# A change to a kernel

A Trainium2 kernel in raw Bass. Each change is traced through the code before it is run; then its result is given, and at the end why.

## The inputs

From the reference program:

~~~python
D_MODEL = 1024
BATCH = 1
SEQ = 256
DEPTH = 1
GRID_W = 64
CTX_LEN = 256
HEAD_DIM = 64
ROPE_THETA = 10000.0
NORM_EPS = 1e-6
Q_BLOCK = 128
DIFF_HEADS = 4
DIFF_V_DIM = 2 * HEAD_DIM
DIFF_WIDTH = DIFF_HEADS * DIFF_V_DIM
GQA_Q_HEADS = 8
GQA_KV_HEADS = 2
GQA_GROUP = GQA_Q_HEADS // GQA_KV_HEADS
GQA_WIDTH = GQA_Q_HEADS * HEAD_DIM
MIX_WIDTH = DIFF_WIDTH + GQA_WIDTH
GQA_KV_WIDTH = GQA_KV_HEADS * HEAD_DIM
IN_COLS = 3 * DIFF_WIDTH + GQA_WIDTH + 2 * GQA_KV_WIDTH
_IN_SPLITS = (DIFF_WIDTH, 2 * DIFF_WIDTH, 3 * DIFF_WIDTH,
              3 * DIFF_WIDTH + GQA_WIDTH, 3 * DIFF_WIDTH + GQA_WIDTH + GQA_KV_WIDTH)
PEER_HEADS = 8
PEER_N_KEYS = 128
PEER_N_EXPERTS = PEER_N_KEYS * PEER_N_KEYS
PEER_QUERY_DIM = 256
PEER_HALF = PEER_QUERY_DIM // 2
PEER_TOPK = 16
PEER_CHUNK = 128
CONV_WIDTH = 512
CONV_K = 31
HGRN_HEADS = 4
HGRN_DK = 128
HGRN_DV = 128
HGRN_KW = HGRN_HEADS * HGRN_DK
HGRN_VW = HGRN_HEADS * HGRN_DV
CHUNK = 64
MEM_LEN = 256
XA_HEADS = 4
TOP_K = 2
def setup_inputs(seed=0):
    out = dict(first_inputs(seed))
    for name, value in second_inputs(seed + 1).items():
        if name != "x":
            out[name + "_2"] = value
    return out
def setup_inputs(seed=0):
    import zlib
    import numpy as np
    out = dict(_drawn_inputs(seed))
    spreads = {}
    factors = {'norm1_g': 5.014,
     'norm2_g': 5.535,
     'diff_lq1': 8.0,
     'diff_subln_g': 2.946,
     'gqa_q_norm_g': 8.0,
     'gqa_k_norm_g': 8.0,
     'norm_mix_g_2': 3.256,
     'conv_ln_g_2': 25.837,
     'conv_ln_b_2': 28.834,
     'hgrn_onorm_g_2': 7.222,
     'norm_xa_g_2': 8.0,
     'norm_mem_g_2': 4.026,
     'router_group_b_2': 64.0,
     'router_expert_b_2': 29.304,
     'final_norm_g_2': 7.861,
     'diff_lq2': 2.9,
     'conv_b_2': 8.0,
     'norm_ffn_g_2': 8.0,
     'router_group_w_2': 2.99,
     'router_expert_w_2': 2.887,
     'moe_w_gate_2': 2.777}
    for name, (base, spread) in spreads.items():
        noise = np.random.default_rng([zlib.crc32(name.encode()), seed]).standard_normal(out[name].shape)
        drawn = base * np.exp(spread * noise) if base else spread * noise
        out[name] = jnp.asarray(drawn.astype(out[name].dtype))
    for name, factor in factors.items():
        out[name] = (out[name] * factor).astype(out[name].dtype)
    return out
~~~

## The kernel

This version passes the check below. Parts that the changes do not touch are left out, as marked.

~~~python
import math
from contextlib import ExitStack
import numpy as np
import concourse.bass as bass
from concourse import mybir
F32 = mybir.dt.float32
F32R = mybir.dt.float32r
U32 = mybir.dt.uint32
I32 = mybir.dt.int32
ALU = mybir.AluOpType
ACT = mybir.ActivationFunctionType
AX = mybir.AxisListType.X
P = 128
D = 1024
KT = D // P
T = 256
TT = T // P
# ... lines 18 to 84 left out
for _n, _w in (("ident", 128), ("iota", 128), ("ones", 128), ("before", 128), ("halves", 128), ("swap", 128),
# ... lines 86 to 98 left out
FAMILIES = {
    "vector_marks": (("cs_zeroed", 1), ("eps_ready", 1), ("ones_ready", 1), ("sq1_summed", 2), ("picks_ready", 1), ("lprod_ready", 1), ("gs1_ready", 1), ("gk_normed", 1), ("rest_taken", 1), ("mod_taken", 1), ("od_normed", 1), ("pair_ident_ready", 1), ("od1_normed", 1), ("memn_ready", 1), ("fg2_ready", 1), ("fg_mix_ready", 1), ("lbd_ready", 1), ("h3_lo_ready", 1), ("f_ready", 1), ("kk_ready", 1), ("conv_ready", 1), ("conv_centred", 1), ("conv_normed", 1), ("router_scaled", 1), ("bias5_ready", 1), ("logitT_ready", 1), ("chosen_ready", 1),),
    "scalar_marks": (("cs_ready", 1), ("mod_rows_taken", 4), ("lam_exp", 1), ("h3_hi_ready", 1), ("lb_ready", 1), ("logf_ready", 1), ("ms2_taken", 1), ("cross_ready", 1), ("exp5_ready", 1),),
    "tensor_marks": (("mod1_ready", 1), ("lam_sums", 1), ("cross_mm", 1), ("logits_mm", 1), ("logits_turned", 1), ("places_mm", 1),),
# ... lines 103 to 106 left out
    "exponentials_ready": (("exp_ready", 32), ("xexp_ready", 4)),
    "squares_ready": (("sq1_ready", 2), ("sqg_ready", 5), ("sqo_ready", 1), ("sq2_ready", 8), ("sqo1_ready", 1), ("sq2b_ready", 1), ("sqm_ready", 1), ("sqx_ready", 8), ("sqh_ready", 2), ("sqc_ready", 1), ("sqn_ready", 8), ("part5_ready", 2), ("ss5_ready", 1)),
# ... lines 109 to 115 stand in the diff
}
FAMILY, BASE = {}, {}
# ... lines 118 to 122 left out
def base(name):
    return BASE[name]
def build(nc, t):
    ctx = ExitStack()
    with ctx:
# ... lines 128 to 133 left out
        def S(name):
            name = FAMILY.get(name, name)
            if name not in sems:
                sems[name] = ctx.enter_context(nc.semaphore(name))
            return sems[name]
        def three(ap, n):
            return ap.rearrange("p (a b) -> p a b", a=n)
# ... lines 141 to 147 left out
        X = sb("X", KT * T)
        H = sb("H", KT * T)
# ... lines 150 to 152 left out
        small, work = misc[:, 0:2300], misc[:, 2300:6396]
        bank = [ctx.enter_context(nc.psum_tensor(f"bank{i}", [P, 512], F32)) for i in range(8)]
# ... lines 155 to 160 left out
        def area(start, cols):
            return big[:, start:start + cols]
        ident, ones, halves, swap = cst("ident"), cst("ones"), cst("halves"), cst("swap")
        Xv, Hv = three(X[:], KT), three(H[:], KT)
# ... lines 165 to 230 left out
        gathered = [area(18432 + 2 * UNIT * i, 2 * UNIT) for i in range(GATHERS)]
        ring_parts, big_parts = (
# ... lines 233 to 239 stand in the diff
        eps2 = small[:, 659:660]
        up = area(0, 4 * (CONV_K - 1 + T)).rearrange("p (c t) -> p c t", c=4)
# ... lines 242 to 261 left out
        first_parts = [nc.alloc_sbuf_tensor_at(f"first{i}_parts", [P, cols], F32R, offset=place_of[where] + 4 * a).ap()
# ... lines 263 to 283 left out
        xmx, xnmx, xrs, xri = (small[:, 1532 + 8 * i:1540 + 8 * i] for i in range(4))
        w_exp = [area(20480, 12288), area(8192, 12288)]
# ... lines 286 to 292 stand in the diff
        ffn_g = work[:, 0:1024]
        hg = three(area(4096, 1024), KT)
        hg_spent = area(4096, 1024)
        y_hi, y_lo = (big_parts[:, a:a + 1024] for a in (6144, 5120))
        sel, selw = three(area(7168, 256), TT), three(area(7424, 256), TT)
        selT = big_parts[:, 7680:7936]
        w_slot = small[:, 136:137]
        silu, hid = small[:, 140:652], small[:, 652:1164]
        hidT = three(small[:, 1164:1676], 4)
        fin_g = const[:, 256:1280]
        x5 = three(work[:, 2048:4096], TT)
        chosen, weight, place = (three(small[:, 1700 + 64 * i:1764 + 64 * i], TT) for i in range(3))
        r_w = three(small[:, 1892:2180], KT)
# ... lines 306 to 315 left out
        most, rnd = rr[:, 20:21], rr[:, 21:22]
        rounds = rr[:, 22:23].bitcast(I32)
        ss5, ri5 = rr[:, 24:26], rr[:, 26:28]
# ... lines 319 to 321 left out
        fin_part = rr[:, 32:36]
# ... lines 323 to 372 left out
        def _(sp):
# ... lines 374 to 421 left out
            for m in range(RING, PAIRS2):
# ... lines 423 to 431 left out
                if m == 32:
                    sp.dma_start(ffn_g, t["ffn_g"].broadcast_to([P, D])).then_inc(S("router_in"), 16)
                if m == 12:
                    sp.dma_start(r_w.rearrange("p k n -> p (k n)"), t["router_w"]).then_inc(S("router_in"), 16)
# ... lines 436 to 457 left out
            sp.wait_ge(S("h_tok_ready"), base("h_tok_ready") + 3)
# ... lines 459 to 468 left out
            sp.wait_ge(S("places_mm"), base("places_mm") + 1)
            sp.dma_start(fin_g, t["final_g"].broadcast_to([P, D])).then_inc(S("final_in"), 16)
# ... lines 471 to 478 left out
            with sp.If(n > 1):
                with sp.Fori(1, n) as r:
                    with sp.Fori(0, 3) as i:
                        for f in range(PHASES):
                            load_again(r * 16 + i * PHASES + f, i * PHASES + f, f)
# ... lines 484 to 489 stand in the diff
        def _(pool):
# ... lines 491 to 504 left out
        def _(act):
            chain = [0]
            def link(ins):
                chain[0] += 1
                ins.then_inc(S("act_own"), 1)
                act.wait_ge(S("act_own"), chain[0])
            act.wait_ge(S("c_in"), 16)
            act.wait_ge(S("cs_zeroed"), base("cs_zeroed") + 1)
            act.activation(cs32[:, :, 0:2], three(cT, KT), ACT.Silu).then_inc(S("cs_ready"), 1)
# ... lines 514 to 518 left out
            act.activation(sq[:, :, T:2 * T], Xv, ACT.Square).then_inc(S("sq1_ready"), 1)
            act.wait_ge(S("ctx_in"), 16)
            act.activation(sq[:, :, 0:T], ctxT, ACT.Square).then_inc(S("sq1_ready"), 1)
            act.wait_ge(S("ss1_ready"), base("ss1_ready") + 1)
            act.wait_ge(S("eps_ready"), base("eps_ready") + 1)
            act.activation(rs1, bank[6][:], ACT.Sqrt, scale=1.0 / D, bias=eps).then_inc(S("std1_ready"), 1)
            for n in range(4):
                first_done(act, "mod", 4 * n + 3)
                act.activation(mod_rows[:, n * 512:(n + 1) * 512], bank[n][:], ACT.Copy).then_inc(S("mod_rows_taken"), 1)
# ... lines 528 to 536 left out
            for half in range(2):
                c = slice(4 * half, 4 * half + 4)
                act.activation(hAll_hi[:, c, :], hAll[:, c, :], ACT.Copy).then_inc(S("hAll_hi_ready"), 1)
            def lead_in(m):
# ... lines 541 to 545 left out
                act.activation(high_of(m), split_unit(m), ACT.Copy).then_inc(S("in_hi_ready"), 1)
# ... lines 547 to 550 left out
            for n, (what, i) in enumerate(W_IN_UNITS):
# ... lines 552 to 555 left out
                if what == "gq":
                    act.activation(sq[:, 2 + i // 2, (i % 2) * T:(i % 2 + 1) * T], src, ACT.Square).then_inc(S("sqg_ready"), 1)
                    act.activation(dst[what](i), src, ACT.Copy, scale=v("gq_g")).then_inc(S("win_taken"), 1)
                else:
                    act.activation(dst[what](i), src, ACT.Copy).then_inc(S("win_taken"), 1)
                for m in LEAD_AT.get(n, ()):
                    lead_in(m)
                if (what, i) == ("gk", 0):
                    act.wait_ge(S("win_taken"), n + 1)
                    act.activation(sq[:, 0, :], gkT, ACT.Square).then_inc(S("sqg_ready"), 1)
# ... lines 566 to 573 left out
                if n == 13:
                    act.wait_ge(S("rest_summed"), 1)
                    act.activation(rest_rows, bank[7][:], ACT.Copy).then_inc(S("rest_rows_taken"), 1)
# ... lines 577 to 580 left out
            def exps(i):
                slot = P_slot(i)
                for r in range(2):
# ... lines 584 to 587 left out
                    act.activation(Pb[:, slot, r, :], bank[score_bank(i, r)][:], ACT.Exp, scale=score_scale(i, r),
                                   bias=nmx[:, c:c + 1], accum_out=rsum[:, c:c + 1]).then_inc(S("exp_ready"), 1)
# ... lines 590 to 650 left out
            def gate_exp(s):
                act.wait_ge(S("best_ready"), s + 1)
                act.activation(gate[:, s % 2, :], best[:, s % 2, :], ACT.Exp, bias=gmax[:, s % 2:s % 2 + 1],
                               accum_out=gsum[:, s % 2:s % 2 + 1]).then_inc(S("gate_exp"), 1)
# ... lines 655 to 802 left out
            for lev in range(LEVELS + 2):
# ... lines 804 to 806 left out
                if lev == 0:
# ... lines 808 to 810 left out
                    act.activation(rs2n[:, P:T], bank[6][:, 0:P], ACT.Copy).then_inc(S("ms2_taken"), 1)
# ... lines 812 to 818 left out
            act.activation(cross, three(bank[7][:], 4), ACT.Copy).then_inc(S("cross_ready"), 1)
            for n in range(2):
# ... lines 821 to 823 left out
                act.activation(sqh[:, 2 * n:2 * n + 2, :].rearrange("p h t -> p (h t)"), bank[6 + n][:], ACT.Square).then_inc(S("sqh_ready"), 1)
            act.wait_ge(S("conv_centred"), base("conv_centred") + 1)
            act.activation(sqc, cv, ACT.Square).then_inc(S("sqc_ready"), 1)
            take2([("gr", 4)])
            act.wait_ge(S("varc_ready"), base("varc_ready") + 1)
            act.activation(rstdc, bank[5][:, 0:T], ACT.Sqrt, scale=1.0 / CC, bias=eps).then_inc(S("stdc_ready"), 1)
            for n in range(2):
                act.wait_ge(S("ssh_ready"), base("ssh_ready") + n + 1)
                act.activation(rsh[:, n * 512:(n + 1) * 512], bank[6 + n][:], ACT.Sqrt, scale=1.0 / P, bias=eps).then_inc(S("stdh_ready"), 1)
            act.wait_ge(S("ms2_taken"), base("ms2_taken") + 1)
            act.activation(rs2n, rs2n, ACT.Sqrt, scale=1.0 / D, bias=eps).then_inc(S("std2n_ready"), 1)
            take2([("gr", 5)])
            act.wait_ge(S("conv_normed"), base("conv_normed") + 1)
            for i in range(4):
                act.activation(cv[:, i, :], cv[:, i, :], ACT.Silu, scale=v("conv_ln_g", i), bias=v("conv_ln_b", i)).then_inc(S("conv_act"), 1)
            act.wait_ge(S("conv_act"), 4)
            act.activation(cv_hi, cv, ACT.Copy).then_inc(S("cv_hi_ready"), 1)
            take2([("gr", i) for i in (6, 7)])
            for n in range(2):
                act.wait_ge(S("och_normed"), 2 * n + 2)
                act.activation(och_hi[:, 2 * n:2 * n + 2, :], och[:, 2 * n:2 * n + 2, :], ACT.Copy).then_inc(S("och_hi_ready"), 1)
# ... lines 845 to 847 left out
            for i in range(4):
                lead2(22 + i)
                act.wait_ge(S("merged"), i + 1)
                act.activation(mix_hi[:, 2 * i:2 * i + 2, :], gcs[:, 2 * i:2 * i + 2, :], ACT.Copy).then_inc(S("mix_hi_ready"), 1)
            for k in range(KT):
                if k < KT - 1:
                    lead2(26 + k)
                act.wait_ge(S("x3_ready"), base("x3_ready") + k + 1)
                act.activation(sqn[:, k, :], Xv[:, k, :], ACT.Square).then_inc(S("sqn_ready"), 1)
                act.activation(h_hi[:, k, :], Xv[:, k, :], ACT.Copy, scale=v("norm_xa_g", k)).then_inc(S("h4_hi_ready"), 1)
# ... lines 858 to 860 left out
            act.activation(rsn, bank[6][:, 0:T], ACT.Sqrt, scale=1.0 / D, bias=eps).then_inc(S("stdn_ready"), 1)
# ... lines 862 to 868 left out
            def take_xPT(h):
                act.wait_ge(S("xPT_mm"), h + 1)
                act.activation(xPT[:, h, :, :].rearrange("p k q -> p (k q)"), bank[6 + h % 2][:], ACT.Copy).then_inc(S("xPT_ready"), 1)
# ... lines 872 to 875 left out
            def take_values(h):
                act.wait_ge(S("xpv_ready"), base("xpv_ready") + h + 1)
                act.activation(h_hi[:, 2 * h:2 * h + 2, :], three(second_bank("xq", 4 + h)[:], 2), ACT.Copy).then_inc(S("xo_hi_ready"), 1)
# ... lines 879 to 894 left out
                lead2(m)
            def take_turned(half, sums):
# ... lines 897 to 909 stand in the diff
            for tt in range(TT):
# ... lines 911 to 917 stand in the diff
            act.wait_ge(S("rounds_ready"), 1)
# ... lines 919 to 935 stand in the diff
                    silu_of(r * 16 + i)
                    take_gathered(r * 16 + i + 1)
                    take_y(r * 16 + i)
                silu_of(r * 16 + 15)
# ... lines 940 to 958 stand in the diff
            at = [0]
# ... lines 960 to 1624 left out
                    pe.wait_ge(S("xo_lo_ready"), base("xo_lo_ready") + i + 1)
                project_split([("xo", i)], h_hi, h_lo, ("xo_hi_ready", base("xo_hi_ready") + 4), ("xo_lo_ready", base("xo_lo_ready") + 4))
# ... lines 1627 to 1641 stand in the diff
            for i in range(1, 7):
                outputs(i)
                turn_tokens(i - 1)
            for k in range(6):
                route(k)
            outputs(7)
# ... lines 1648 to 1681 stand in the diff
            gather(0)
            pe.wait_ge(S("rounds_ready"), 1)
            n = pe.value_load(rounds[0:1, :], min_val=1, max_val=4)
            def both(out, slots, weights, k, n):
                for a in range(2):
                    c = slice(a * CAP, (a + 1) * CAP)
                    last = nc.tensor.matmul(out[c, :], slots[:, c], weights[a], start=(k == 0), stop=(k == n - 1))
                return last
# ... lines 1690 to 1694 left out
            def gate_up(q, r, m, f):
                pe.wait_ge(S("hg_ready"), q + 1)
                for g in range(4):
# ... lines 1698 to 1722 stand in the diff
                for g in range(4, 6):
                    places = [three(x, 2) for x in landed(r, m, f, g)]
                    for b in range(2):
                        if g == 4 and not last_pair:
# ... lines 1727 to 1733 stand in the diff
                gate_up(q, r, m, f)
                scatter(q - 1)
# ... lines 1736 to 1738 left out
            with pe.Fori(0, n) as r:
# ... lines 1740 to 1749 left out
                pe.wait_ge(S("selT_ready"), q0 + 15)
# ... lines 1751 to 1754 left out
                pe.wait_ge(S("selT_ready"), q0 + 16)
                for b in range(2):
# ... lines 1757 to 1765 stand in the diff
        @block.vector
        def _(dve):
            chain = [0]
            def link(ins):
                chain[0] += 1
                ins.then_inc(S("dve_own"), 1)
                dve.wait_ge(S("dve_own"), chain[0])
# ... lines 1773 to 1776 left out
            for side in (1, 0):
                dve.wait_ge(S("sq1_ready"), base("sq1_ready") + 2 - side)
                a = slice(side * T, (side + 1) * T)
                dve.reduce_sum(sq_sum[:, a], sq[:, :, a].rearrange("p k t -> p t k"), AX).then_inc(S("sq1_summed"), 1)
            dve.wait_ge(S("const_in"), 16)
            dve.reduce_sum(group_sum, ident.rearrange("p (j m) -> p m j", j=4)[:, 0:2, :], AX)
            dve.tensor_copy(group_pick, ident.rearrange("p (j m) -> p m j", j=4)[:, 0, :]).then_inc(S("picks_ready"), 1)
# ... lines 1784 to 1786 left out
            link(dve.reciprocal(rs1, rs1))
# ... lines 1788 to 1791 left out
            link(dve.tensor_tensor(hAll[:, :, T:2 * T], Xv, wide(rs1[:, T:2 * T], KT), ALU.mult))
            dve.wait_ge(S("mod1_ready"), base("mod1_ready") + 1)
            link(dve.tensor_tensor(mod3[:, 0:16, :], three(bank[7][:, 0:32], 16), each(v("b_mod", 0, 16), 2), ALU.add))
# ... lines 1795 to 1799 left out
            for k in range(KT):
                dve.tensor_scalar(hAll[:, k, T:2 * T], hAll[:, k, T:2 * T], gs_x[:, k:k + 1], mod3[:, k, 0:1],
                                  ALU.mult, ALU.add).then_inc(S("h_x_ready"), 1)
# ... lines 1803 to 1822 left out
            def rope(x, n):
# ... lines 1824 to 1831 left out
                dve.tensor_tensor(x, rt[:, 0, 0:n, :], rt[:, 1, 0:n, :], ALU.add).then_inc(S("rope_done"), 1)
                dve.wait_ge(S("rope_done"), i + 1)
            def rest_in(m):
                dve.wait_ge(S("in_hi_ready"), m + 1)
                dve.tensor_tensor(split_unit(m, ring_parts), split_unit(m), high_of(m), ALU.subtract).then_inc(S("in_lo_ready"), 1)
            for n in range(3):
                mod_pair()
                if n in (0, 1):
                    c = slice(4 * n, 4 * n + 4)
                    dve.wait_ge(S("hAll_hi_ready"), n + 1)
                    dve.tensor_tensor(hAll_lo[n], hAll[:, c, :], hAll_hi[:, c, :], ALU.subtract).then_inc(S("hAll_lo_ready"), 1)
# ... lines 1843 to 1983 left out
            def dot(b):
# ... lines 1985 to 1988 left out
                dve.scalar_tensor_tensor(u, u, 1.0, x_pairs[b // (BLOCKS // 2)][:, b % 2, :], ALU.mult, ALU.mult,
                                         accum_out=dots[:, b % 32:b % 32 + 1]).then_inc(S("dot_ready"), 1)
# ... lines 1991 to 2183 left out
            dve.tensor_tensor(cv, cv, wide(mean, 4), ALU.subtract).then_inc(S("conv_centred"), 1)
# ... lines 2185 to 2190 left out
            for n in range(2):
# ... lines 2192 to 2197 left out
                if n == 0:
                    dve.wait_ge(S("cv_hi_ready"), base("cv_hi_ready") + 1)
                    dve.tensor_tensor(cv_lo, cv, cv_hi, ALU.subtract).then_inc(S("cv_lo_ready"), 1)
            for n in range(2):
                dve.wait_ge(S("och_hi_ready"), base("och_hi_ready") + n + 1)
                dve.tensor_tensor(och_lo[:, 2 * n:2 * n + 2, :], och[:, 2 * n:2 * n + 2, :], och_hi[:, 2 * n:2 * n + 2, :],
                                  ALU.subtract).then_inc(S("och_lo_ready"), 1)
            dve.wait_ge(S("std2n_ready"), base("std2n_ready") + 1)
            link(dve.reciprocal(rs2n, rs2n))
            def mix_rest(i):
                dve.wait_ge(S("mix_hi_ready"), base("mix_hi_ready") + i + 1)
                dve.tensor_tensor(mix_lo[:, 2 * i:2 * i + 2, :], gcs[:, 2 * i:2 * i + 2, :], mix_hi[:, 2 * i:2 * i + 2, :],
                                  ALU.subtract).then_inc(S("mix_lo_ready"), 1)
            for i in range(4):
# ... lines 2212 to 2214 left out
                for k in (2 * i, 2 * i + 1):
                    dve.scalar_tensor_tensor(Xv[:, k, :], Xv[:, k, :], v("final_norm_g", k), rs2n, ALU.mult, ALU.mult).then_inc(S("x2n_ready"), 1)
            for i in range(4):
# ... lines 2218 to 2220 left out
                dve.tensor_tensor(gcs[:, 2 * i:2 * i + 2, :], gcs[:, 2 * i:2 * i + 2, :], grs[:, 2 * i:2 * i + 2, :], ALU.add).then_inc(S("merged"), 1)
# ... lines 2222 to 2225 left out
            dve.wait_ge(S("x2n_ready"), base("x2n_ready") + KT)
            dve.wait_ge(S("router_in"), 32)
            dve.tensor_tensor(r_w, r_w, each(v("norm_ffn_g", 0, 8), 36), ALU.mult).then_inc(S("router_scaled"), 1)
            for i in range(8):
                second_done(dve, "mix", i)
                dve.tensor_tensor(Xv[:, i, :], second_bank("mix", i)[:, 0:T], Xv[:, i, :], ALU.add).then_inc(S("x3_ready"), 1)
                dve.wait_ge(S("h4_hi_ready"), base("h4_hi_ready") + i + 1)
                dve.wait_ge(S("x3_ready"), base("x3_ready") + i + 1)
                dve.scalar_tensor_tensor(h_lo[:, i, :], Xv[:, i, :], v("norm_xa_g", i), h_hi[:, i, :], ALU.mult, ALU.subtract).then_inc(S("h4_lo_ready"), 1)
# ... lines 2235 to 2249 left out
            def x_normalise(h):
                c = slice(2 * h, 2 * h + 2)
                dve.wait_ge(S("xexp_ready"), base("xexp_ready") + h + 1)
                link(dve.reciprocal(xri[:, c], xrs[:, c]))
                dve.tensor_tensor(xP[:, h, :, :], xP[:, h, :, :], each(xri[:, c], T), ALU.mult).then_inc(S("xP_ready"), 1)
            def values_rest(h):
                dve.wait_ge(S("xo_hi_ready"), base("xo_hi_ready") + h + 1)
                dve.tensor_tensor(h_lo[:, 2 * h:2 * h + 2, :], three(second_bank("xq", 4 + h)[:], 2), h_hi[:, 2 * h:2 * h + 2, :],
                                  ALU.subtract).then_inc(S("xo_lo_ready"), 1)
# ... lines 2259 to 2274 left out
            for i in range(8):
                second_done(dve, "xo", i)
                dve.tensor_tensor(Xv[:, i, :], second_bank("xo", i)[:, 0:T], Xv[:, i, :], ALU.add).then_inc(S("x4_ready"), 1)
                if i < 6:
                    rest2(42 + i)
# ... lines 2280 to 2307 stand in the diff
                ins = dve.max(gm8[:, tt, :], g8[:, tt, :])
            link(ins)
            for tt in range(TT):
                dve.max_index(gi8[:, tt, :], gm8[:, tt, :], g8[:, tt, :])
            link(dve.tensor_tensor(gex, logit[:, :, 0:GROUPS], gm8[:, :, 0:1].broadcast_to([P, TT, GROUPS]), ALU.subtract))
# ... lines 2313 to 2318 left out
            for tt in range(TT):
                ins = dve.reduce_sum(i8[:, tt, :], prod[:, tt, :, :].rearrange("p g e -> p e g"), AX)
# ... lines 2321 to 2327 left out
            dve.tensor_tensor(e21.unsqueeze(2), em8[:, :, 1:2], em8[:, :, 0:1], ALU.subtract).then_inc(S("shifted5"), 1)
            link(dve.tensor_copy(eif, ei8[:, :, 0:2]))
            dve.scalar_tensor_tensor(eid, gif.broadcast_to([P, TT, TOP_K]), float(PER_GROUP), eif, ALU.mult, ALU.add).then_inc(S("eid_ready"), 1)
            dve.wait_ge(S("eid_ready"), 1)
            oh, ohw, picked = (three(scr[:, a:a + 64], TT) for a in (0, 72, 184))
            for tt in range(TT):
                dve.tensor_scalar(chosen[:, tt, :], cst("iota")[:, 0:EXPERTS], eid[:, tt, 0:1], None, ALU.is_equal)
                ins = dve.tensor_scalar(oh[:, tt, :], cst("iota")[:, 0:EXPERTS], eid[:, tt, 1:2], None, ALU.is_equal)
            link(ins)
            dve.tensor_tensor(chosen, chosen, oh, ALU.add).then_inc(S("chosen_ready"), 1)
            dve.tensor_scalar(cmp4, cst("iota")[:, 0:4], float(CAP), None, ALU.mult)
            dve.wait_ge(S("chosen_ready"), base("chosen_ready") + 1)
# ... lines 2340 to 2349 stand in the diff
                    for a in range(2):
                        e = slice(2 * p + a, 2 * p + a + 1) if isinstance(p, int) else bass.ds(p * 2 + a, 1)
                        ins = nc.vector.tensor_scalar(out[:, tt, a * CAP:(a + 1) * CAP], iota_cap, place[:, tt, e], scale[:, tt, e],
# ... lines 2353 to 2359 stand in the diff
            dve.wait_ge(S("exp5_ready"), base("exp5_ready") + 1)
            link(dve.reduce_sum(gsm, gex, AX))
            link(dve.scalar_tensor_tensor(den, e21, 1.0, gsm, ALU.add, ALU.mult))
            link(dve.reciprocal(w12[:, :, 0], den))
# ... lines 2364 to 2368 left out
            link(dve.tensor_tensor(weight, weight, ohw, ALU.add))
# ... lines 2370 to 2374 left out
            def middle(q, p, moved=None):
                one_hot(selw, weight, p).then_inc(S("selw_ready"), 1)
                if moved is not None:
                    dve.wait_ge(S("selw_ready"), q + 1)
                    nc.vector.tensor_scalar(place, place, -float(CAP), None, ALU.add).then_inc(S("place_moved"), 1)
                    dve.wait_ge(S("place_moved"), moved)
# ... lines 2381 to 2416 stand in the diff
        a = a.T
        return np.ascontiguousarray(a.reshape(-1, P, a.shape[1]).transpose(1, 0, 2)).reshape(P, -1)
# ... lines 2419 to 2439 left out
    for n, k in (("lam_q", "q"), ("lam_k", "k")):
        vec[n] = np.zeros((P, 2), np.float32)
# ... lines 2442 to 2447 left out
    first = {"mod": tiles(g["w_mod"][0]), "dq": w_in[0:4], "dk": w_in[4:8], "dv": w_in[8:12], "gq": tiles(gq),
# ... lines 2449 to 2454 left out
    o["first"][15:17] = tiles(g["w_in"][0][:, 1024:1536], 2 * P)
# ... lines 2456 to 2494 left out
        half = 1 << lev
# ... lines 2496 to 2514 left out
~~~

## The check

Each version is built for the chip and then run in the instruction-level simulator with its race detector on. The run must end, and the outputs must be finite and agree with the reference within bounds. A version can fail by a data race, a semaphore race, a deadlock, NaN or inf, wrong values, a read of memory that it has not written, or a refusal by the build. The simulator fills memory that was never written with NaN and refuses most reads of bytes that still belong to an earlier tile.

## Change 1, to the kernel above

~~~diff
--- before.py
+++ after.py
@@ -109,7 +109,7 @@
     "deviation_ready": (("std1_ready", 1), ("stdg_ready", 2), ("stdo_ready", 1), ("std2_ready", 1), ("stdo1_ready", 1), ("std2b_ready", 1), ("stdm_ready", 1), ("stdx_ready", 1), ("stdc_ready", 1), ("stdh_ready", 2), ("std2n_ready", 1), ("stdn_ready", 1), ("std5_ready", 2), ("part5_scaled", 2), ("std6_ready", 2)),
     "sums_ready": (("ss1_ready", 1), ("ssg_ready", 2), ("sso_ready", 1), ("ss2_ready", 1), ("sso1_ready", 1), ("ss2b_ready", 1), ("ssm_ready", 1), ("ssx_ready", 1), ("ms2_ready", 1), ("meanc_ready", 1), ("varc_ready", 1), ("ssh_ready", 2), ("ssn_ready", 1)),
     "h_ready": (("h_x_ready", 8), ("H3_ready", 8), ("xq_taken", 8), ("h_tok_ready", 3)),
-    "x_ready": (("x1_ready", 16), ("x2_ready", 8), ("x2n_ready", 8), ("x3_ready", 8), ("x4_ready", 8), ("x5_ready", 4)),
+    "x_ready": (("x1_ready", 16), ("x2_ready", 8), ("x2n_ready", 8), ("x3_ready", 8), ("x4_ready", 8), ("x5_ready", 5)),
     "high_parts_ready": (("cv_hi_ready", 1), ("och_hi_ready", 2), ("mix_hi_ready", 4), ("h4_hi_ready", 8), ("xo_hi_ready", 4)),
     "low_parts_ready": (("cv_lo_ready", 1), ("och_lo_ready", 2), ("mix_lo_ready", 4), ("h4_lo_ready", 8), ("xo_lo_ready", 4)),
     "vectors_in": (("mem_in", 16), ("masks_in", 16), ("final_in", 16)),
@@ -233,7 +233,6 @@
             nc.alloc_sbuf_tensor_at(f"{name}_parts", [P, cols], F32R, offset=place_of[name]).ap()
             for name, cols in (("ring", RING * 2 * UNIT), ("big", P * T)))
         fg2, gain2 = three(misc[:, 700:1724], KT), small[:, 668:676]
-        zeros = small[:, 136:648]
         sqx0, sqx1 = three(H[:, UNIT:2 * UNIT], KT), three(area(18432, UNIT), KT)
         rsx = area(13440, 256)
         rs2n = area(18048, 256)
@@ -286,7 +285,7 @@
         slot_at = [[w[:, 2048 * s:2048 * (s + 1)] for w in w_exp] for s in range(6)]
         slot_at += [[ring[:, 4096 * a + 2048 * s:4096 * a + 2048 * (s + 1)] for a in range(2)] for s in range(2)]
         slot_at += [[H[:], work[:, 2048:4096]], [X[:], work[:, 0:2048]]]
-        h_tok, x_tok = three(area(0, 2048), TT), three(area(2048, 2048), TT)
+        h_tok = three(area(0, 2048), TT)
         x_turned = [bank[b][:] for b in range(4, 8)]
         junk5 = three(area(4096, 2048), 4)
         logitT = area(6144, 256)
@@ -484,6 +483,7 @@
                     load_again(r * 16 + 15, 15, 0)
             for tt in range(TT):
                 sp.wait_ge(S("out_ready"), tt + 1)
+                sp.wait_ge(S("out_scaled"), tt + 1)
                 sp.dma_start(t["out"][tt * P:(tt + 1) * P, :], x5[:, tt, :]).then_inc(S("out_written"), 16)
             sp.wait_ge(S("out_written"), 16 * TT)
         @block.gpsimd
@@ -897,13 +897,7 @@
                 act.wait_ge(S("x_turned"), half + 1)
                 for tt in range(TT):
                     act.activation(junk5[:, 2 * half + tt, :], x_turned[2 * tt + half], ACT.Square, accum_out=sums[:, tt:tt + 1]).then_inc(S("ss5_tok"), 1)
-            def copy_turned(half):
-                if half == 1:
-                    act.wait_ge(S("h_tok_ready"), base("h_tok_ready") + 2)
-                for tt in range(TT):
-                    act.activation(x_tok[:, tt, half * 512:(half + 1) * 512], x_turned[2 * tt + half], ACT.Copy).then_inc(S("x_tok_ready"), 1)
             take_turned(0, first5)
-            copy_turned(0)
             act.activation(spare5[:, 0:1], eps, ACT.Sqrt)
             take_turned(1, second5)
             act.wait_ge(S("bias5_ready"), base("bias5_ready") + 1)
@@ -911,7 +905,6 @@
                 act.wait_ge(S("ss5_tok"), 3 + tt)
                 act.activation(ss5[:, tt:tt + 1], second5[:, tt:tt + 1], ACT.Sqrt, scale=1.0 / D, bias=bias5[:, tt:tt + 1]).then_inc(S("std5_ready"), 1)
             act.activation(spare5[:, 1:2], eps, ACT.Exp)
-            copy_turned(1)
             act.wait_ge(S("shifted5"), 2)
             act.activation(gex, gex, ACT.Exp)
             act.activation(e21, e21, ACT.Exp).then_inc(S("exp5_ready"), 1)
@@ -919,17 +912,17 @@
             n = act.value_load(rounds[0:1, :], min_val=1, max_val=4)
             def silu_of(q):
                 act.wait_ge(S("gate_mm"), q + 1)
-                nc.scalar.activation(silu, bank[4][:], ACT.Silu).then_inc(S("silu_ready"), 1)
+                nc.scalar.activation(silu, bank[0][:], ACT.Silu).then_inc(S("silu_ready"), 1)
             def take_gathered(q):
                 for b in range(2):
                     act.wait_ge(S(("gather_half", "gather_mm")[b]), q + 1)
-                    nc.scalar.activation(hg[:, 4 * b:4 * b + 4, :].rearrange("p k n -> p (k n)"), bank[6 + b][:], ACT.Copy).then_inc(
+                    nc.scalar.activation(hg[:, 4 * b:4 * b + 4, :].rearrange("p k n -> p (k n)"), bank[2 + b][:], ACT.Copy).then_inc(
                         S(("hg_half", "hg_ready")[b]), 1)
             def take_y(q):
                 act.wait_ge(S("down_mm"), q + 1)
                 act.wait_ge(S("selT_ready"), q + 1)
                 for b in range(2):
-                    nc.scalar.activation(y_hi[:, 512 * b:512 * (b + 1)], bank[6 + b][:], ACT.Copy, scale=w_slot).then_inc(S("y_hi_ready"), 1)
+                    nc.scalar.activation(y_hi[:, 512 * b:512 * (b + 1)], bank[2 + b][:], ACT.Copy, scale=w_slot).then_inc(S("y_hi_ready"), 1)
             with act.Fori(0, n) as r:
                 take_gathered(r * 16)
                 with act.Fori(0, EXPERTS // 2 - 1) as i:
@@ -940,19 +933,22 @@
                 take_y(r * 16 + 15)
             act.activation(fin_part[:, 2:3], eps, ACT.Sqrt)
             for tt in range(TT):
-                act.wait_ge(S("x5_ready"), base("x5_ready") + tt + 1)
-                act.activation(hg_spent[:, tt * 512:(tt + 1) * 512], x5[:, tt, 0:512], ACT.Square, accum_out=fin_part[:, tt:tt + 1]).then_inc(S("part5_ready"), 1)
+                act.wait_ge(S("round_done0"), n)
+                act.activation(hg_spent[:, tt * 512:(tt + 1) * 512], bank[4 + 2 * tt][:], ACT.Square, accum_out=fin_part[:, tt:tt + 1]).then_inc(S("part5_ready"), 1)
                 act.wait_ge(S("part5_ready"), base("part5_ready") + tt + 1)
                 act.activation(fin_part[:, tt:tt + 1], fin_part[:, tt:tt + 1], ACT.Identity, scale=1.0 / D, bias=eps).then_inc(S("part5_scaled"), 1)
             for tt in range(TT):
                 if tt == 0:
                     act.wait_ge(S("ss5_first"), 1)
                 else:
-                    act.wait_ge(S("x5_ready"), base("x5_ready") + tt + 3)
-                    act.activation(hg_spent[:, tt * 512:(tt + 1) * 512], x5[:, tt, 512:1024], ACT.Square, accum_out=ss5[:, tt:tt + 1]).then_inc(S("ss5_ready"), 1)
+                    act.wait_ge(S("round_done1"), n)
+                    act.activation(hg_spent[:, tt * 512:(tt + 1) * 512], bank[5 + 2 * tt][:], ACT.Square, accum_out=ss5[:, tt:tt + 1]).then_inc(S("ss5_ready"), 1)
                     act.wait_ge(S("ss5_ready"), base("ss5_ready") + 1)
                 act.wait_ge(S("part5_scaled"), base("part5_scaled") + tt + 1)
                 act.activation(ss5[:, tt:tt + 1], ss5[:, tt:tt + 1], ACT.Sqrt, scale=1.0 / D, bias=fin_part[:, tt:tt + 1]).then_inc(S("std6_ready"), 1)
+            for tt in range(TT):
+                act.wait_ge(S("x5_ready"), base("x5_ready") + 4 + tt)
+                act.activation(x5[:, tt, 0:512], x5[:, tt, 0:512], ACT.Copy, scale=ri5[:, tt:tt + 1]).then_inc(S("out_scaled"), 1)
         @block.tensor
         def _(pe):
             pair = [0]
@@ -1627,15 +1623,14 @@
             def turn_tokens(k):
                 pe.wait_ge(S("x4_ready"), base("x4_ready") + k + 1)
                 for tt in range(TT):
-                    last = nc.tensor.transpose(bank[4 + 2 * tt + k // 4][:, (k % 4) * P:(k % 4 + 1) * P], Xv[:, k, tt * P:(tt + 1) * P], ident)
+                    last = nc.tensor.matmul(bank[4 + 2 * tt + k // 4][:, (k % 4) * P:(k % 4 + 1) * P], Xv[:, k, tt * P:(tt + 1) * P], ident,
+                                            start=(k % 4 == 0), stop=(k % 4 == 3), skip_group_check=True)
                 if k % 4 == 3:
                     last.then_inc(S("x_turned"), 1)
             def route(k):
                 if k == 0:
-                    pe.wait_ge(S("x_tok_ready"), 2)
-                    pe.wait_ge(S("h_tok_ready"), base("h_tok_ready") + 1)
                     pe.wait_ge(S("router_scaled"), base("router_scaled") + 1)
-                last = nc.tensor.matmul(bank[4][0:36, 0:T], r_w[:, k, :], Xv[:, k, :], start=(k == 0), stop=(k == KT - 1))
+                last = nc.tensor.matmul(bank[0][0:36, 0:T], r_w[:, k, :], Xv[:, k, :], start=(k == 0), stop=(k == KT - 1))
                 if k == KT - 1:
                     last.then_inc(S("logits_mm"), 1)
             outputs(0)
@@ -1648,34 +1643,23 @@
             for k in (6, 7):
                 turn_tokens(k)
                 route(k)
-            def add_zeros(b, first=False):
-                nc.tensor.matmul(bank[b][:], zeros[:, 0:P], zeros, start=first, stop=False, skip_group_check=True)
-            pe.wait_ge(S("zeros5_ready"), 1)
-            for b in range(4):
-                add_zeros(b, first=True)
-                if b == 0:
-                    pe.wait_ge(S("logitT_ready"), base("logitT_ready") + 1)
-                    for tt in range(TT):
-                        last = nc.tensor.transpose(bank[6][:, 36 * tt:36 * tt + 36], logitT[0:36, tt * P:(tt + 1) * P], ident[0:36, 0:36])
-                    last.then_inc(S("logits_turned"), 1)
-            add_zeros(0)
-            add_zeros(1)
+            pe.wait_ge(S("logitT_ready"), base("logitT_ready") + 1)
+            for tt in range(TT):
+                last = nc.tensor.transpose(bank[2][:, 36 * tt:36 * tt + 36], logitT[0:36, tt * P:(tt + 1) * P], ident[0:36, 0:36])
+            last.then_inc(S("logits_turned"), 1)
             pe.wait_ge(S("chosen_ready"), base("chosen_ready") + 1)
             before = cst("before")
-            nc.tensor.matmul(bank[4][:, 0:32], before, chosen[:, 0, :], start=True, stop=True)
-            nc.tensor.matmul(bank[4][:, 32:64], ones, chosen[:, 0, :], start=True, stop=False)
-            nc.tensor.matmul(bank[4][:, 32:64], before, chosen[:, 1, :], start=False, stop=True)
-            nc.tensor.matmul(bank[4][:, 64:96], ones, chosen[:, 0, :], start=True, stop=False)
-            nc.tensor.matmul(bank[4][:, 64:96], ones, chosen[:, 1, :], start=False, stop=True).then_inc(S("places_mm"), 1)
-            add_zeros(2)
-            add_zeros(3)
+            nc.tensor.matmul(bank[0][:, 0:32], before, chosen[:, 0, :], start=True, stop=True)
+            nc.tensor.matmul(bank[0][:, 32:64], ones, chosen[:, 0, :], start=True, stop=False)
+            nc.tensor.matmul(bank[0][:, 32:64], before, chosen[:, 1, :], start=False, stop=True)
+            nc.tensor.matmul(bank[0][:, 64:96], ones, chosen[:, 0, :], start=True, stop=False)
+            nc.tensor.matmul(bank[0][:, 64:96], ones, chosen[:, 1, :], start=False, stop=True).then_inc(S("places_mm"), 1)
             pe.wait_ge(S("h_tok_ready"), base("h_tok_ready") + 3)
-            pe.wait_ge(S("x_tok_ready"), 4)
             def gather(q):
                 pe.wait_ge(S("sel_ready"), q + 1)
                 for k in range(KT):
                     for tt in range(TT):
-                        last = nc.tensor.matmul(bank[6 + k // 4][:, (k % 4) * P:(k % 4 + 1) * P], h_tok[:, tt, k * P:(k + 1) * P],
+                        last = nc.tensor.matmul(bank[2 + k // 4][:, (k % 4) * P:(k % 4 + 1) * P], h_tok[:, tt, k * P:(k + 1) * P],
                                                 sel[:, tt, :], start=(tt == 0), stop=(tt == TT - 1))
                     if k % 4 == 3:
                         last.then_inc(S(("gather_half", "gather_mm")[k // 4]), 1)
@@ -1698,25 +1682,25 @@
                     places = [three(x, 4) for x in landed(r, m, f, g)]
                     for k in range(4):
                         n = 4 * (g % 2) + k
-                        last = both(bank[4 + g // 2], hg[:, n, :], [x[:, k, :] for x in places], n, KT)
+                        last = both(bank[g // 2], hg[:, n, :], [x[:, k, :] for x in places], n, KT)
                     last.then_inc(S(("gate_half", "gate_mm", "up_half", "up_mm")[g]), 1)
             def scatter(q):
                 pe.wait_ge(S("y_lo_ready"), q * 2 + 2)
                 for tt in range(TT):
                     for b in range(2):
                         c = slice(512 * b, 512 * (b + 1))
-                        nc.tensor.matmul(bank[2 * tt + b][:], selT[:, tt * P:(tt + 1) * P], y_hi[:, c],
+                        nc.tensor.matmul(bank[4 + 2 * tt + b][:], selT[:, tt * P:(tt + 1) * P], y_hi[:, c],
                                          start=False, stop=False, skip_group_check=True)
-                        nc.tensor.matmul(bank[2 * tt + b][:], selT[:, tt * P:(tt + 1) * P], y_lo[:, c],
+                        nc.tensor.matmul(bank[4 + 2 * tt + b][:], selT[:, tt * P:(tt + 1) * P], y_lo[:, c],
                                          start=False, stop=False, skip_group_check=True)
             def turn(q):
                 pe.wait_ge(S("hid_ready"), q + 1)
                 for k in range(4):
-                    last = nc.tensor.transpose(bank[4][:, k * P:(k + 1) * P], hid[:, k * P:(k + 1) * P], ident)
+                    last = nc.tensor.transpose(bank[0][:, k * P:(k + 1) * P], hid[:, k * P:(k + 1) * P], ident)
                 last.then_inc(S("turn_mm"), 1)
                 pe.wait_ge(S("selw_ready"), q + 1)
                 for tt in range(TT):
-                    last = nc.tensor.transpose(bank[5][:, tt * P:(tt + 1) * P], selw[:, tt, :], ident)
+                    last = nc.tensor.transpose(bank[1][:, tt * P:(tt + 1) * P], selw[:, tt, :], ident)
                 last.then_inc(S("selT_mm"), 1)
             def down(q, r, m, f, last_pair=False):
                 pe.wait_ge(S("hidT_ready"), q + 1)
@@ -1727,7 +1711,7 @@
                             pe.wait_ge(S(("hg_half", "hg_ready")[b]), q + 2)
                         for k in range(2):
                             n = 2 * (g - 4) + k
-                            last = both(bank[6 + b], hidT[:, n, :], [w[:, k, 512 * b:512 * (b + 1)] for w in places], n, 4)
+                            last = both(bank[2 + b], hidT[:, n, :], [w[:, k, 512 * b:512 * (b + 1)] for w in places], n, 4)
                     last.then_inc(S(("down_half", "down_mm")[g - 4]), 1)
             def expert_pair(q, r, m, f):
                 pe.wait_ge(S("selT_ready"), q)
@@ -1757,9 +1741,9 @@
                     c = slice(512 * b, 512 * (b + 1))
                     pe.wait_ge(S("y_lo_ready"), q0 * 2 + (31 + b))
                     for tt in range(TT):
-                        nc.tensor.matmul(bank[2 * tt + b][:], selT[:, tt * P:(tt + 1) * P], y_hi[:, c],
+                        nc.tensor.matmul(bank[4 + 2 * tt + b][:], selT[:, tt * P:(tt + 1) * P], y_hi[:, c],
                                          start=False, stop=False, skip_group_check=True)
-                        last = nc.tensor.matmul(bank[2 * tt + b][:], selT[:, tt * P:(tt + 1) * P], y_lo[:, c],
+                        last = nc.tensor.matmul(bank[4 + 2 * tt + b][:], selT[:, tt * P:(tt + 1) * P], y_lo[:, c],
                                                 start=False, stop=True, skip_group_check=True)
                     last.then_inc(S(f"round_done{b}"), 1)
                 gather(q0 + 16)
@@ -2280,28 +2264,26 @@
                 if i == 7:
                     dve.memset(g8, -3.0e38)
                 if i == 5:
-                    dve.wait_ge(S("x_tok_ready"), 2)
+                    dve.wait_ge(S("ss5_tok"), 2)
                     dve.wait_ge(S("router_in"), 48)
                     for tt in range(TT):
                         ins = dve.tensor_tensor(h_tok[:, tt, 0:512], x_turned[2 * tt], ffn_g[:, 0:512], ALU.mult)
                     ins.then_inc(S("h_tok_ready"), 1)
-                if i == 1:
-                    dve.memset(zeros, 0.0).then_inc(S("zeros5_ready"), 1)
                 if i == 6:
                     dve.wait_ge(S("ss5_tok"), 2)
                     dve.tensor_scalar(bias5, first5, 1.0 / D, EPS, ALU.mult, ALU.add).then_inc(S("bias5_ready"), 1)
             dve.wait_ge(S("logits_mm"), base("logits_mm") + 1)
-            dve.tensor_copy(logitT[0:36, :], bank[4][0:36, 0:T]).then_inc(S("logitT_ready"), 1)
+            dve.tensor_copy(logitT[0:36, :], bank[0][0:36, 0:T]).then_inc(S("logitT_ready"), 1)
             dve.wait_ge(S("ss5_tok"), 3)
             dve.tensor_tensor(h_tok[:, 0, 512:], x_turned[1], ffn_g[:, 512:], ALU.mult).then_inc(S("h_tok_ready"), 1)
             dve.wait_ge(S("std5_ready"), base("std5_ready") + 2)
             link(dve.reciprocal(ri5, ss5))
             dve.wait_ge(S("logits_turned"), base("logits_turned") + 1)
             for tt in range(TT):
-                turned, r = bank[6][:, 36 * tt:36 * tt + 36], ri5[:, tt:tt + 1]
+                turned, r = bank[2][:, 36 * tt:36 * tt + 36], ri5[:, tt:tt + 1]
                 dve.scalar_tensor_tensor(g8[:, tt, 0:GROUPS], turned[:, 0:GROUPS], r, r_b[:, 0:GROUPS], ALU.mult, ALU.add)
             for tt in range(TT):
-                turned, r = bank[6][:, 36 * tt:36 * tt + 36], ri5[:, tt:tt + 1]
+                turned, r = bank[2][:, 36 * tt:36 * tt + 36], ri5[:, tt:tt + 1]
                 ins = dve.scalar_tensor_tensor(logit[:, tt, :], turned, r, r_b, ALU.mult, ALU.add)
             link(ins)
             for tt in range(TT):
@@ -2340,10 +2322,10 @@
             for tt in range(TT):
                 ins = dve.tensor_scalar(picked[:, tt, :], chosen[:, tt, :], ri5[:, tt:tt + 1], None, ALU.mult)
             link(ins)
-            dve.wait_ge(S("x_tok_ready"), 4)
-            dve.tensor_tensor(h_tok[:, 1, 512:], x_tok[:, 1, 512:], ffn_g[:, 512:], ALU.mult).then_inc(S("h_tok_ready"), 1)
+            dve.wait_ge(S("ss5_tok"), 4)
+            dve.tensor_tensor(h_tok[:, 1, 512:], x_turned[3], ffn_g[:, 512:], ALU.mult).then_inc(S("h_tok_ready"), 1)
             dve.wait_ge(S("places_mm"), base("places_mm") + 1)
-            link(dve.tensor_copy(place, three(bank[4][:, 0:64], TT)))
+            link(dve.tensor_copy(place, three(bank[0][:, 0:64], TT)))
             iota_cap = cst("iota")[:, 0:CAP]
             def one_hot(out, scale, p):
                 for tt in range(TT):
@@ -2353,7 +2335,7 @@
                                                       ALU.is_equal, ALU.mult)
                 return ins
             one_hot(sel, picked, 0).then_inc(S("sel_ready"), 1)
-            link(dve.reduce_max(most, bank[4][:, 64:96], AX))
+            link(dve.reduce_max(most, bank[0][:, 64:96], AX))
             link(dve.tensor_scalar(cmp4, cmp4, most, None, ALU.is_lt))
             link(dve.reduce_sum(rnd, cmp4, AX))
             dve.tensor_copy(rounds, rnd).then_inc(S("rounds_ready"), 1)
@@ -2381,36 +2363,36 @@
                     select(q + 1, 0)
                 dve.wait_ge(S("silu_ready"), q + 1)
                 dve.wait_ge(S("up_mm"), q + 1)
-                nc.vector.tensor_tensor(hid, silu, bank[5][:], ALU.mult).then_inc(S("hid_ready"), 1)
+                nc.vector.tensor_tensor(hid, silu, bank[1][:], ALU.mult).then_inc(S("hid_ready"), 1)
                 dve.wait_ge(S("turn_mm"), q + 1)
-                nc.vector.tensor_copy(hidT.rearrange("p k n -> p (k n)"), bank[4][:]).then_inc(S("hidT_ready"), 1)
+                nc.vector.tensor_copy(hidT.rearrange("p k n -> p (k n)"), bank[0][:]).then_inc(S("hidT_ready"), 1)
                 dve.wait_ge(S("selT_mm"), q + 1)
-                nc.vector.tensor_scalar(selT, bank[5][:, 0:T], 0.0, None, ALU.is_gt)
-                nc.vector.reduce_sum(w_slot, bank[5][:, 0:T], AX).then_inc(S("selT_ready"), 1)
+                nc.vector.tensor_scalar(selT, bank[1][:, 0:T], 0.0, None, ALU.is_gt)
+                nc.vector.reduce_sum(w_slot, bank[1][:, 0:T], AX).then_inc(S("selT_ready"), 1)
                 for b in range(2):
                     c = slice(512 * b, 512 * (b + 1))
                     dve.wait_ge(S("y_hi_ready"), q * 2 + b + 1)
-                    nc.vector.scalar_tensor_tensor(y_lo[:, c], bank[6 + b][:], w_slot, y_hi[:, c], ALU.mult, ALU.subtract).then_inc(S("y_lo_ready"), 1)
+                    nc.vector.scalar_tensor_tensor(y_lo[:, c], bank[2 + b][:], w_slot, y_hi[:, c], ALU.mult, ALU.subtract).then_inc(S("y_lo_ready"), 1)
             with dve.Fori(0, n) as r:
                 q0 = r * 16
                 with dve.Fori(0, EXPERTS // 2 - 1) as i:
                     select(q0 + i + 1, i + 1)
                     middle(q0 + i, i)
                 middle(q0 + 15, 15, moved=r + 1)
-            for half in range(2):
-                dve.wait_ge(S(f"round_done{half}"), n)
-                for tt in range(TT):
-                    h_ = slice(half * 512, (half + 1) * 512)
-                    dve.tensor_tensor(x5[:, tt, h_], bank[2 * tt + half][:], x_tok[:, tt, h_], ALU.add).then_inc(S("x5_ready"), 1)
-                    if (half, tt) == (1, 0):
-                        dve.wait_ge(S("x5_ready"), base("x5_ready") + 3)
-                        dve.scalar_tensor_tensor(silu, x5[:, 0, h_], 1.0, x5[:, 0, h_], ALU.mult, ALU.mult,
-                                                 accum_out=ss5[:, 0:1]).then_inc(S("ss5_first"), 1)
+            dve.wait_ge(S("round_done0"), n)
             dve.wait_ge(S("final_in"), base("final_in") + 16)
+            for tt in (1, 0):
+                dve.tensor_tensor(x5[:, tt, 0:512], bank[4 + 2 * tt][:], fin_g[:, 0:512], ALU.mult).then_inc(S("x5_ready"), 1)
+            dve.wait_ge(S("round_done1"), n)
+            dve.tensor_copy(x5[:, 0, 512:], bank[5][:]).then_inc(S("x5_ready"), 1)
+            dve.wait_ge(S("x5_ready"), base("x5_ready") + 3)
+            dve.scalar_tensor_tensor(silu, x5[:, 0, 512:], 1.0, x5[:, 0, 512:], ALU.mult, ALU.mult, accum_out=ss5[:, 0:1]).then_inc(S("ss5_first"), 1)
             for tt in range(TT):
                 dve.wait_ge(S("std6_ready"), base("std6_ready") + tt + 1)
-                link(dve.reciprocal(ri5[:, tt:tt + 1], ss5[:, tt:tt + 1]))
-                dve.scalar_tensor_tensor(x5[:, tt, :], x5[:, tt, :], ri5[:, tt:tt + 1], fin_g, ALU.mult, ALU.mult).then_inc(S("out_ready"), 1)
+                dve.reciprocal(ri5[:, tt:tt + 1], ss5[:, tt:tt + 1]).then_inc(S("x5_ready"), 1)
+                dve.wait_ge(S("x5_ready"), base("x5_ready") + 4 + tt)
+                dve.scalar_tensor_tensor(x5[:, tt, 512:], (x5[:, 0, 512:], bank[7][:])[tt], ri5[:, tt:tt + 1], fin_g[:, 512:], ALU.mult, ALU.mult).then_inc(
+                    S("out_ready"), 1)
 def lay_out(inputs):
     g = {k: np.asarray(a) for k, a in inputs.items()}
     def features(a):
~~~

### Trace

1. The diff, in order.
 - `x_ready`: `x5_ready` grows from 4 to 5.
 - `zeros` (small 136:648) and `x_tok` (big 2048:4096) go.
 - SP gains a wait on `out_scaled`.
 - ACT loses `copy_turned`. Expert banks 4,5,6,7 become 0,1,2,3. The final squares read banks 4, 6 and 7. A new loop scales `x5[:, tt, 0:512]`.
 - PE: `turn_tokens` becomes an accumulating identity matmul, `route` uses bank 0, the zero matmuls go, turned logits use bank 2, places use bank 0, and scatter targets banks 4-7.
 - DVE: `h_tok` reads PSUM under `ss5_tok`, banks are renamed, and the tail is rewritten.

2. Do the identity matmuls leave x correctly in banks 4-7? For tt=0, k=0..3 write bank 4 columns 0, 128, 256 and 384, with `start=(k % 4 == 0)`. The Trainium skill's PSUM page says a first matmul clears the bits of the whole 2 KiB bank and a later one overwrites where the bit is clear. So k=1,2,3 overwrite and set their columns. k=4..7 do the same in bank 5; tt=1 uses 6 and 7. Every column then has its bit set, so `scatter` with `start=False` adds onto x, through all rounds. The residual that `x_tok` carried is now in the bank, and the removed zero matmuls have no remaining job.

3. Does anything else write banks 4-7 after this? `route`, places, `turn`, `gather`, `gate_up` and `down` print banks 0-3 only. The old map 4,5,6,7 to 0,1,2,3 is applied on PE, ACT and DVE alike: `silu_of` bank 0, `hid` bank 1, `hidT` bank 0, `selT` bank 1, `y` banks 2 and 3. No printed reader is left on an old bank.

4. Can `route(0)` hit an unread `outputs` bank? It follows `turn_tokens(5)`, whose wait is `base("x4_ready") + 6`, so outputs 0..5 have been read. Output 6 may be live, and output 7 is issued only before `route(6)`. `second_bank` is left out. Since `turn_tokens` already used 4-7 among the outputs, they plausibly rotate in 0-3, and index modulo four would put 6 and 7 in banks 2 and 3. The printed lines show no clash.

5. Turned logits go to bank 2 after `turn_tokens(7)`, which waits for all eight x4 reads, and after `logitT_ready`. DVE reads bank 2 after `logits_turned`; `gather(0)` rewrites it after `sel_ready`, later on DVE. Places overwrite bank 0 after `chosen_ready`, later than the `logitT` copy. `reduce_max` of bank 0 is closed by `rounds_ready`, waited by PE before the expert loop.

6. First reads of the turned x. ACT half 0 squares banks 4 and 6, giving `ss5_tok` 2; DVE then reads `x_turned[0]` and `[2]`, the same banks. Half 1: ACT bank 5 gives 3, and DVE reads `x_turned[1]`; ACT bank 7 gives 4, and DVE reads `x_turned[3]`. Each bank is read by one engine, then the other. The first scatter comes after PE waits `h_tok_ready` + 3, behind all of these. That count is still three increments. The `x_tok_ready` waits removed on DVE have been replaced by `ss5_tok`.

7. Deadlock? DVE at i=5 needs `ss5_tok` 2, hence `x_turned` 1, hence x4 up to index 3, already issued by DVE. ACT no longer waits for `h_tok_ready`. No cycle appears. `zeros` overlapped `silu`; its removal takes away an access only.

8. Tail counts. `x5_ready`: two multiplies (1, 2), copy of bank 5 (3), reciprocals (4, 5), matching the table's 5. All are DVE increments, and DVE waits for 3 before the first reciprocal, so +4 means that `ri5[:,0]` is written. ACT waits +4 and +5 before scaling halves tt 0 and 1; both were written before +3. SP waits `out_ready` and `out_scaled`, each tt+1, and each is incremented in tt order by one engine. `out_scaled` is one new name against two dropped.

9. Values. The first half is x·fin_g, then scaled by `ri5`. The second is a copy (tt 0) or bank 7 (tt 1) times `ri5` and `fin_g`. The squares come from the banks before gain: half 0 from banks 4 and 6, half 1 from DVE's copy for tt 0 and bank 7 for tt 1. These give the same normalisation. Overwriting `x5[:, 0, 512:]` follows its sum through `ss5_first`, ACT and `std6_ready`. The last multiply has one tensor input in PSUM, which is legal on VectorE.

10. Do ACT and DVE collide in the tail? After `round_done0`, ACT squares bank 4 then bank 6, while DVE uses `for tt in (1, 0)`: bank 6 then bank 4. No semaphore orders these reads. The skill says that even reads by two engines in one bank and quadrant at one moment collide. Times from the skill's cycle rows: ACT on 512 PSUM elements is about (172+512)/1.2 = 570 ns; DVE about (120+512)/0.96 = 658 ns. DVE reaches bank 4 near 658, after ACT left it at 570. ACT needs `part5_ready` and a small Identity before bank 6, starting near 750 or later, after DVE left at 658. Both engines are released by the same event, and the ACT table is warmed by the preceding Sqrt. The bytes are only read, so no value depends on the order; the separation rests on timing.

11. Bank 5 against bank 7: DVE copies bank 5, and ACT squares bank 7 only after `ss5_first`, which follows that copy. DVE reads bank 7 only after `std6_ready` + 2, which follows ACT's square. PE's remaining `gather` is in banks 2 and 3. Meanwhile b=1 scatter writes banks 5 and 7 beside the reads of 4 and 6, so these are disjoint. Ordered.

12. Weighing. Accumulation, counts and replaced waits close. The riskiest access is the reversed pair of reads of banks 4 and 6, kept apart by `for tt in (1, 0)` and the small Identity, without a semaphore. A detector that demands an order between reads would report it as B; one that looks for overlap would see none. The hidden `second_bank` is a smaller doubt. The forecast leans towards a pass.

Verdict before the run: it passes the check (chance of passing: 62 in 100).

### Result

The version failed with a data race.

~~~text
PsumBankConflict: PSUM bank conflict (core 0): DVE READ(bank4) and the earlier Activation READ(bank4) both use PSUM bank 4, partitions 0-31, and nothing orders them: the earlier instruction is Activation instruction #1294 and engine DVE is only synchronized with Activation instructions through #1292.
Prior Instruction I-4815 : ACT Activation wait:S[round_done0]>=R[Activation_tmp_load_misc_4758] out=[dt.float32@big_set+4096:[[32768, 128], [1, 512]], dt.float32@misc_set+2248:[[6396, 128], [1, 1]]] in=[dt.float32@bank4_set:[[512, 128], [1, 512]], 0, 1, 0] func=ActivationFunctionType.Square  update:S[squares_ready]++1
Current Instruction I-13686 : DVE TensorTensor out=[dt.float32@misc_set+4348:[[6396, 128], [1, 512]]] in=[dt.float32@bank4_set:[[512, 128], [1, 512]], dt.float32@const_set+256:[[1280, 128], [1, 512]]] op=AluOpType.mult  update:S[x_ready]++1
~~~

## Trying a fix

Step 10 found it: I-4815 is ACT's `tt = 0` Square of bank 4, I-13686 DVE's bank 4 multiply by `fin_g`, unordered. Bank 6 has the mirrored gap. Each engine needs the other's first-read count before its second bank; existing `part5_ready` and `x5_ready` supply both.

~~~diff
--- before.py
+++ after.py
@@ -935,4 +935,6 @@
             for tt in range(TT):
                 act.wait_ge(S("round_done0"), n)
+                if tt == 1:
+                    act.wait_ge(S("x5_ready"), base("x5_ready") + 1)
                 act.activation(hg_spent[:, tt * 512:(tt + 1) * 512], bank[4 + 2 * tt][:], ACT.Square, accum_out=fin_part[:, tt:tt + 1]).then_inc(S("part5_ready"), 1)
                 act.wait_ge(S("part5_ready"), base("part5_ready") + tt + 1)
@@ -2383,4 +2385,6 @@
             dve.wait_ge(S("final_in"), base("final_in") + 16)
             for tt in (1, 0):
+                if tt == 0:
+                    dve.wait_ge(S("part5_ready"), base("part5_ready") + 1)
                 dve.tensor_tensor(x5[:, tt, 0:512], bank[4 + 2 * tt][:], fin_g[:, 0:512], ALU.mult).then_inc(S("x5_ready"), 1)
             dve.wait_ge(S("round_done1"), n)
~~~

DVE reads bank 4 after ACT's first `part5_ready`; ACT reads bank 6 after DVE's first `x5_ready`. Neither first read waits on the other engine, so no cycle forms. No increment or table count changes. Banks 5 and 7 are disjoint or ordered by `std6_ready`. The remaining risk is a second fault, in the output scaling or the values, hidden by this stop; it looks small. Chance of passing: 88 in 100.

The patched version passed the check.

The run confirms that the patch closes the reported race and that the check finds no second fault behind it. DVE's wait orders the reported pair on bank 4, and ACT's wait orders the mirrored pair on bank 6, which no message reported; the patched version was not run on a chip. The patch cures the fault. It gives up only the freedom of each engine's second read to start before the other's first has finished. The two hunks ran together, so neither is proven alone. DVE could wait on `part5_scaled` instead, a later signal than needed.

## Why change 1 failed

Any two accesses by ACT and DVE to one PSUM bank in the same 32-partition quadrant need an order, reads included. The rule comes from the message, and the Trainium skill's PSUM page agrees: VectorE and ScalarE reads of one bank and quadrant collide, with error 1004 and mostly wrong data. Before the change ACT squared `x5` in SBUF, so only DVE read the result banks. A chip is exposed whenever the reads overlap; whether they would is not run.

The trace in hindsight. Step 10 found the pair and wrote "No semaphore orders these reads", then let "the separation rests on timing" stand as a close. Step 12 repeated this and forecast a pass, although the check runs with a race detector, which demands an order even between two reads of one PSUM bank and quadrant by different engines.

The timing was unsound as well. It assumed that both engines start together. ACT still has `act.activation(fin_part[:, 2:3], eps, ACT.Sqrt)` to run after the last `take_y`, and the skill gives about 2.66 µs for a switch of table set. If that load is still running at `round_done0`, ACT starts late, and its bank 4 read can fall on DVE's second read; this is not run. "No value depends on the order" missed that colliding reads return wrong data.

Step 4's modulo-four rotation was a guess rather than a finding. The counts in steps 6, 8 and 11 hold, and the patched version passed with all of them unchanged.

To carry over. When a change puts accesses of two engines on the same PSUM bank and quadrant, as here by moving ACT's read from SBUF to the bank itself, find for each such pair a semaphore that orders one engine's access after the other's. A staggered bank order and estimated durations do not replace it, even when both accesses are reads.
